# A change to a kernel

A Trainium2 kernel in raw Bass. Each change is traced through the code before it is run; then its result is given, and at the end why.

## The inputs

From the reference program:

~~~python
D_MODEL = 1024
BATCH = 1
SEQ = 256
DEPTH = 2
GRID_W = 64
CTX_LEN = 256
HEAD_DIM = 64
ROPE_THETA = 10000.0
NORM_EPS = 1e-6
NEG_INF = -1e30
A_HEADS = 8
A_KV_HEADS = 2
A_WINDOW = 128
A_BLOCK = 128
B_HEADS = 8
NA_ROWS = 8
NA_COLS = 16
NA_COL_BLOCK = 16
NA_BAND = 32
C_HEADS = 4
C_VDIM = 2 * HEAD_DIM
C_BLOCK = 128
PEER_HEADS = 8
PEER_KEYS = 128
PEER_TOPK = 16
PEER_QDIM = 256
N_EXPERTS = PEER_KEYS * PEER_KEYS
PEER_CHUNK = 128
A_Q_W = A_HEADS * HEAD_DIM
A_KV_W = A_KV_HEADS * HEAD_DIM
B_W = B_HEADS * HEAD_DIM
C_QK_W = C_HEADS * 2 * HEAD_DIM
C_V_W = C_HEADS * C_VDIM
IN_SPLITS = (A_Q_W, A_KV_W, A_KV_W, B_W, B_W, B_W, C_QK_W, C_QK_W, C_V_W, D_MODEL, D_MODEL, D_MODEL)
IN_W = 6912
kernel_name = "hybrid_dit_gqa_natten_diffattn_peer"
_drawn_inputs = setup_inputs
def setup_inputs(seed: int = 0) -> dict:
    key = jax.random.key(seed)
    ks = jax.random.split(key, 24)
    D = D_MODEL
    def nrm(k, shape, s):
        return jax.random.normal(k, shape, jnp.float32) * s
    return {
        "x": nrm(ks[0], (BATCH, SEQ, D), 1.0),
        "c": nrm(ks[1], (BATCH, D), 1.0),
        "ctx": nrm(ks[2], (BATCH, CTX_LEN, D), 1.0),
        "c_ctx": nrm(ks[3], (D,), 1.0),
        "w_mod": nrm(ks[4], (DEPTH, D, 6 * D), 0.5 * D ** -0.5),
        "b_mod": nrm(ks[5], (DEPTH, 6 * D), 0.01),
        "g_norm1": 1.0 + nrm(ks[6], (DEPTH, D), 0.05),
        "g_norm2": 1.0 + nrm(ks[7], (DEPTH, D), 0.05),
        "w_in": nrm(ks[8], (DEPTH, D, IN_W), D ** -0.5),
        "a_sink": nrm(ks[9], (DEPTH, A_HEADS), 0.5),
        "b_rpb": nrm(ks[10], (DEPTH, B_HEADS, 2 * NA_ROWS - 1, 2 * NA_COLS - 1), 0.1),
        "c_lambda": nrm(ks[11], (DEPTH, 4, HEAD_DIM), 0.1),
        "c_subln": 1.0 + nrm(ks[12], (DEPTH, C_V_W), 0.05),
        "w_branch_a": nrm(ks[13], (DEPTH, A_Q_W, D), A_Q_W ** -0.5),
        "w_branch_b": nrm(ks[14], (DEPTH, B_W, D), B_W ** -0.5),
        "w_branch_c": nrm(ks[15], (DEPTH, C_V_W, D), C_V_W ** -0.5),
        "w_out": nrm(ks[16], (DEPTH, D, D), D ** -0.5),
        "peer_wq": nrm(ks[17], (DEPTH, D, PEER_HEADS * PEER_QDIM), D ** -0.5),
        "peer_keys": nrm(ks[18], (DEPTH, PEER_HEADS, 2, PEER_KEYS, PEER_QDIM // 2), (PEER_QDIM // 2) ** -0.5),
        "peer_u": nrm(ks[19], (DEPTH, N_EXPERTS, D), D ** -0.5),
        "peer_v": nrm(ks[20], (DEPTH, N_EXPERTS, D), PEER_HEADS ** -0.5),
        "g_final": 1.0 + nrm(ks[21], (D,), 0.05),
    }
def setup_inputs(seed=0):
    import zlib
    import numpy as np
    out = dict(_drawn_inputs(seed))
    spreads = {}
    factors = {'b_mod': 3.599,
     'g_norm1': 3.926,
     'g_norm2': 2.738,
     'a_sink': 8.0,
     'b_rpb': 8.0,
     'c_lambda': 3.005,
     'c_subln': 4.996}
    for name, (base, spread) in spreads.items():
        noise = np.random.default_rng([zlib.crc32(name.encode()), seed]).standard_normal(out[name].shape)
        drawn = base * np.exp(spread * noise) if base else spread * noise
        out[name] = __import__('jax').numpy.asarray(drawn.astype(out[name].dtype))
    for name, factor in factors.items():
        out[name] = (out[name] * factor).astype(out[name].dtype)
    return out
~~~

## The kernel

This version passes the check below. Parts that the changes do not touch are left out, as marked.

~~~python
import math
from contextlib import ExitStack
import numpy as np
import concourse.bass as bass
from concourse import mybir
P = 128
D = 1024
DC = D // P
N_LAT = 256
N_CTX = 256
T = N_LAT + N_CTX
TT = T // P
DEPTH = 2
GRID_W = 64
HD = 64
KEYS = 128
PH = 8
TOPK = 16
HK = PH * TOPK
# ... lines 20 to 23 left out
RING = 4
BLOCKS = 16
PAIR = BLOCKS * P
MOD_UNITS = 6 * DC
MOD_PAIRS = MOD_UNITS // 2
# ... lines 29 to 38 stand in the diff
ROPED = [k for k, (name, _) in enumerate(UNITS) if name[0] != "b"]
UNIT_AT = {unit: k for k, unit in enumerate(UNITS)}
STREAMS = [[0, 1], [0]]
PASSES = [(0, 1), (0, 0), (1, 0)]
STEPS = [[(l, s, u, qt) for s in STREAMS[l] for u in range(12) for qt in range(2)] for l in range(DEPTH)]
STEP0 = [0, len(STEPS[0])]
BIASED = {}
for _l in range(DEPTH):
# ... lines 47 to 64 stand in the diff
C_COND = C_GF + DC
C_SINK = C_COND + 2 * DC
C_LAM = C_SINK + DEPTH * 8
C_ALL = C_LAM + DEPTH * 4 * HD
# ... lines 69 to 74 stand in the diff
    AX = mybir.AxisListType
    ctx = ExitStack()
    with ctx:
        def sb(name, shape, dt=fp32):
            return ctx.enter_context(nc.sbuf_tensor(name, shape, dt))
        def sem(name):
            return ctx.enter_context(nc.semaphore(name))
# ... lines 82 to 88 stand in the diff
        modc = sb("modc", [P, MOD_UNITS, 2])
        a1 = sb("a1", [P, DC, 2])
# ... lines 91 to 93 left out
        ps = ctx.enter_context(nc.psum_tensor("ps", [P, 8, 512], fp32))
        ident = const[:, K_IDENT:K_IDENT + P]
        ones = const[:, K_ONES:K_ONES + P]
        iota = const[:, K_IOTA:K_IOTA + P]
        rot = const[:, K_ROT:K_ROT + P]
        zero = const[:, K_ZERO:K_ZERO + P]
        cos = const[:, K_COS:K_COS + N_LAT]
# ... lines 101 to 106 stand in the diff
        vb = big[:, o + 512:o + 2560].rearrange("p (t c) -> p t c", t=TT)
        vc = big[:, o + 2560:o + 4608].rearrange("p (t c) -> p t c", t=TT)
# ... lines 109 to 118 left out
        sig = big[:, o + 2048:o + 3072].rearrange("p (b t) -> p b t", b=2)
        prodt = big[:, o + 3072:o + 4096].rearrange("p (b t) -> p b t", b=2)
# ... lines 121 to 126 stand in the diff
        sv = big[:, o:o + 256].rearrange("p (u k) -> p u k", u=16)
        si = big[:, o + 256:o + 512].bitcast(u32).rearrange("p (u k) -> p u k", u=16)
        sif = big[:, o + 512:o + 768].rearrange("p (u k) -> p u k", u=16)
# ... lines 130 to 135 left out
        hot = big[:, o + 4608:o + 6656].rearrange("p (h k i) -> p h k i", h=PH, k=TOPK)
# ... lines 137 to 158 stand in the diff
        lam_ready = sem("lam_ready")
# ... lines 160 to 164 left out
        h_ready = sem("h_ready")
# ... lines 166 to 187 left out
        x_ready = sem("x_ready")
# ... lines 189 to 201 stand in the diff
        w_ready = sem("w_ready")
# ... lines 203 to 209 left out
        def wait_pair(eng, p, i=0):
            eng.wait_ge(arrived[p % RING], i * 16 + 16 * (p // RING + 1))
        def block_of(p, b):
            q = p + b // BLOCKS
            return ring[:, q % RING, (b % BLOCKS) * P:(b % BLOCKS + 1) * P]
        def root_at(n=None, l=None, h=None):
            return (0, 5, 6, 7, 12, 13)[n] if n is not None else (1, 8)[l] + h
# ... lines 217 to 219 left out
        @block.sync
# ... lines 221 to 267 stand in the diff
                    m = n * DC + c
# ... lines 269 to 271 left out
            def proj(l):
                p0 = QKV_AT[l]
# ... lines 274 to 282 left out
                for k, (name, u) in enumerate(UNITS):
                    n = N_LAT if (l == DEPTH - 1 and name[1] == "q") else T
                    if k % 2 == 0:
                        wait_pair(pe, p0 + k // 2)
                    if k == 0:
                        pe.wait_ge(h_ready, (0 if l == 0 else 3) * DC + DC)
# ... lines 289 to 294 left out
                    if k % 2 == 1:
                        pe.wait_ge(proj_done, l * NU + k + 1)
                        pe.sem_inc(released, 1)
# ... lines 298 to 309 left out
                pe.sem_inc(released, 1)
                for w in range(2):
# ... lines 312 to 317 left out
                    for c in range(DC):
                        if c % 4 == 0:
                            wait_pair(pe, q0 + c // 4)
# ... lines 321 to 327 left out
                        if c == 3:
                            last.then_inc(released, 1)
# ... lines 330 to 392 left out
            def head_norm(l):
                n = T if len(STREAMS[l]) == 2 else N_LAT
                for h in range(4):
                    g = 4 * l + h
                    pe.wait_ge(cn_sq, g + 1)
                    mm(ps[:, h, 0:n], ones, sq[:, h % 2, 0:n], start=True, stop=True).then_inc(cn_sum, 1)
            def merge(l):
                n = T if len(STREAMS[l]) == 2 else N_LAT
                p0 = MERGE_AT[l]
                pe.wait_ge(cn_ready, 4 * (l + 1))
                b = 0
                for item in range(6 * DC):
# ... lines 405 to 409 left out
                    count = DC if item % 2 == 0 else 4
                    for c in range(count):
                        if b % BLOCKS == 0:
                            wait_pair(pe, p0 + b // BLOCKS)
                        src = h1[:, c, 0:n] if item % 2 == 0 else yt[:, 4 * branch + c, 0:n]
                        last = mm(ps[:, bank, 0:n], block_of(p0, b), src, start=(c == 0), stop=(c == count - 1))
                        b += 1
                        if b % BLOCKS == 0:
                            if c == count - 1:
                                last.then_inc(merge_done, 1)
                                pe.wait_ge(merge_done, g + 1)
                                pe.sem_inc(released, 1)
                            else:
                                last.then_inc(released, 1)
                        elif c == count - 1:
                            last.then_inc(merge_done, 1)
            def w_out(l):
                n = T if len(STREAMS[l]) == 2 else N_LAT
                p0 = WOUT_AT[l]
                pe.wait_ge(m_ready, DC * (l + 1))
                for j in range(DC):
                    if j % 2 == 0:
                        wait_pair(pe, p0 + j // 2)
# ... lines 433 to 435 left out
                    last.then_inc(wout_done, 1)
# ... lines 437 to 444 stand in the diff
                        wait_pair(pe, p0 + u // 2)
# ... lines 446 to 450 left out
                    last.then_inc(pq_done, 1)
# ... lines 452 to 481 stand in the diff
                            last = mm(ps[:, k, q * ROWS:(q + 1) * ROWS], hot_j[:, k, q, :], hot_i[:, k, q, :],
# ... lines 483 to 486 left out
                    with pe.Fori(1, 16) as i:
                        for k in range(2):
# ... lines 489 to 509 stand in the diff
                        expert_values(0, k - 1)
# ... lines 511 to 529 left out
            pe.wait_ge(inputs_in, 48)
# ... lines 531 to 538 stand in the diff
                merge(l)
# ... lines 540 to 546 left out
        def _(act):
# ... lines 548 to 550 left out
            def link(ins):
                order[0] += 1
                ins.then_inc(act_order, 1)
                act.wait_ge(act_order, order[0])
            def root(at, w):
                act.wait_ge(inverse_ready, at + 1)
                nc.scalar.activation(rstd[:, 0:w], rstd[:, 0:w], ACT.Sqrt).then_inc(root_ready, 1)
            def squares(n):
                need, c0, c1 = norm_x(n)
                if need:
                    act.wait_ge(x_ready, need)
                for c in range(DC):
                    m = n * DC + c
# ... lines 564 to 570 stand in the diff
                    for at, s in enumerate(streams):
                        o = dst[:, c, at * N_LAT:(at + 1) * N_LAT]
                        last = nc.scalar.activation(o, o, ACT.Identity, bias=modc[:, kind * DC + c, s:s + 1])
                    last.then_inc(h_ready, 1)
# ... lines 575 to 577 left out
            for l in range(DEPTH):
                streams = STREAMS[l]
                n = T if len(streams) == 2 else N_LAT
# ... lines 581 to 586 stand in the diff
                    act.wait_ge(proj_done, l * NU + k + 1)
# ... lines 588 to 634 left out
                for r, (pl, s) in enumerate(PASSES):
# ... lines 636 to 638 left out
                    shifts((1, 2, 4)[r], l, 3, [s], h2)
# ... lines 640 to 648 stand in the diff
                                             ACT.Copy).then_inc(pickt_copied, 1)
                    for half in range(HALVES):
                        g0 = (r * HALVES + half) * 32
                        n0 = (r * HALVES + half) * ROWS
                        def copy_gates(i, k):
                            act.wait_ge(hot_used, i * 2 + (g0 + k + 1))
                            nc.scalar.activation(gates[:, :, bass.ds(i * 16 + k * 8, 8)],
# ... lines 656 to 672 stand in the diff
                                             ACT.Copy).then_inc(acc_copied, 1)
            squares(5)
        @block.gpsimd
        def _(pool):
            for l in range(DEPTH):
                for a, b in BIASED.items():
# ... lines 679 to 683 left out
                    elif l > 0:
                        pool.wait_ge(h_ready, 3 * DC + DC)
# ... lines 686 to 691 stand in the diff
            order = [0]
            def link(ins):
                order[0] += 1
                ins.then_inc(dve_order, 1)
                dve.wait_ge(dve_order, order[0])
            def inverse_root(at, src, dst, count):
                link(v.tensor_scalar(dst, src, 1.0 / count, EPS, ALU.mult, ALU.add))
                v.reciprocal(dst, dst).then_inc(inverse_ready, 1)
                dve.wait_ge(root_ready, at + 1)
            def norm(n, gain, streams, dst):
                need, c0, c1 = norm_x(n)
                dve.wait_ge(sq_summed, (n + 1) * DC)
                inverse_root(root_at(n), ps[:, 0, 0:c1 - c0], rstd[:, 0:c1 - c0], D)
                for c in range(DC):
                    for at, s in enumerate(streams):
                        cols = slice(at * N_LAT, (at + 1) * N_LAT)
# ... lines 708 to 710 left out
            def modulation(l):
# ... lines 712 to 717 left out
                last.then_inc(lam_dots, 1)
# ... lines 719 to 727 stand in the diff
                    last = v.scalar_tensor_tensor(dst[:, :, :], modc[:, kind * DC:(kind + 1) * DC, :], 1.0,
                                                  small[:, base + gcol:base + gcol + DC].unsqueeze(2)
                                                  .to_broadcast([P, DC, 2]), ALU.add, ALU.mult)
                last.then_inc(mod_ready, 1)
                dve.wait_ge(mod_ready, l + 1)
# ... lines 733 to 747 left out
            def attention(l):
                steps = STEPS[l]
                sinks = small[:, C_SINK + 8 * l:C_SINK + 8 * (l + 1)]
                def maxima(i):
# ... lines 752 to 769 left out
                    v.tensor_scalar(st[:, 2:4], st[:, 0:2], -1.0, None, ALU.mult).then_inc(max_ready, 1)
                def normalise(i):
# ... lines 772 to 780 left out
                    if u < 8:
                        v.tensor_scalar(p0, p0, st[:, 8:9], None, ALU.mult)
                        v.tensor_scalar(p1, p1, st[:, 9:10], None, ALU.mult).then_inc(prob_ready, 1)
                    else:
                        link(v.tensor_scalar(p1, p1, st[:, 9:10], lam[:, 5:6], ALU.mult, ALU.mult))
                        v.scalar_tensor_tensor(p0, p0, st[:, 8:9], p1, ALU.mult, ALU.add).then_inc(prob_ready, 1)
# ... lines 787 to 810 left out
            def merge(l):
# ... lines 812 to 828 left out
                for j in range(DC):
                    dve.wait_ge(wout_done, DC * l + j + 1)
                    for at, s in enumerate(STREAMS[l]):
                        cols = slice(at * N_LAT, (at + 1) * N_LAT)
# ... lines 833 to 855 left out
            def picks_of(r, tt):
                for q in range(4):
# ... lines 858 to 864 stand in the diff
                link(v.tensor_tensor(cand.rearrange("p h (i j) -> p h i j", i=TOPK), first, second, ALU.add))
# ... lines 866 to 876 left out
                for w in range(2):
                    at = posf[:, w * HK:(w + 1) * HK].rearrange("p (h k) -> p h k", h=PH)
# ... lines 879 to 883 left out
                dve.wait_ge(topexp_ready, 2 * r + tt + 1)
                link(v.tensor_reduce(exs[:, 0:8], ex, AX.X, ALU.add))
                link(v.reciprocal(exs[:, 8:16], exs[:, 0:8]))
                v.tensor_tensor(picks[:, tt, 2, :].rearrange("p (h k) -> p h k", h=PH), ex,
# ... lines 888 to 927 stand in the diff
                    cols = slice(s * N_LAT, (s + 1) * N_LAT)
                    v.scalar_tensor_tensor(x[:, c, cols], ps[:, c // 2, o:o + N_LAT], modc[:, 5 * DC + c, s:s + 1],
                                           x[:, c, cols], ALU.mult, ALU.add).then_inc(x_ready, 1)
# ... lines 931 to 949 left out
def blocks(w):
# ... lines 951 to 967 stand in the diff
            out += [blocks(part[gate][:, cols]), blocks(branch[:, cols])]
# ... lines 969 to 976 stand in the diff
def bias_tiles(rpb):
# ... lines 978 to 1010 left out
def kernel(**inputs):
# ... lines 1012 to 1019 left out
        small += [columns(a["g_norm1"][l]), columns(a["g_norm2"][l]), columns(a["b_mod"][l]), columns(a["c_subln"][l])]
# ... lines 1021 to 1034 stand in the diff
    args = [nc.dram_tensor(name, m.shape, mybir.dt.from_np(m.dtype), kind="ExternalInput").ap()
            for name, m in arrays.items()]
# ... lines 1037 to 1041 left out
~~~

## The check

Each version is built for the chip and then run in the instruction-level simulator with its race detector on. The run must end, and the outputs must be finite and agree with the reference within bounds. A version can fail by a data race, a semaphore race, a deadlock, NaN or inf, wrong values, a read of memory that it has not written, or a refusal by the build. The simulator fills memory that was never written with NaN and refuses most reads of bytes that still belong to an earlier tile.

## Change 1, to the kernel above

~~~diff
--- before.py
+++ after.py
@@ -29,10 +29,10 @@
 QKV_PAIRS = 15
 MERGE_PAIRS = 18
 WOUT_PAIRS = 4
-PQ_PAIRS = 9
+WQ_PAIRS = 8
 HALVES = 2
 ROWS = KEYS // HALVES
-LAYER_PAIRS = MOD_PAIRS + QKV_PAIRS + MERGE_PAIRS + WOUT_PAIRS + PQ_PAIRS
+MOD_GROUPS = 6 * D // 512
 UNITS = ([("aq", u) for u in range(4)] + [("ak", 0)] + [("bq", u) for u in range(4)] + [("bk", u) for u in range(4)]
          + [("cq", u) for u in range(4)] + [("ck", u) for u in range(4)])
 NU = len(UNITS)
@@ -47,18 +47,40 @@
     for _n, (_, _s, _u, _q) in enumerate(STEPS[_l]):
         if _s == 0 and 4 <= _u < 8:
             BIASED[STEP0[_l] + _n] = len(BIASED)
-MOD_AT, QKV_AT, MERGE_AT, WOUT_AT, PQ_AT, UV_AT = [], [], [], {}, {}, {}
-_p = 0
-for _l in range(DEPTH):
-    MOD_AT.append(_p); _p += MOD_PAIRS
-    QKV_AT.append(_p); _p += QKV_PAIRS
-    MERGE_AT.append(_p); _p += MERGE_PAIRS
-    WOUT_AT[_l] = _p; _p += WOUT_PAIRS
-    for _r, (_pl, _ps) in enumerate(PASSES):
-        if _pl == _l:
-            PQ_AT[_r] = _p; _p += PQ_PAIRS
-            UV_AT[_r] = _p; _p += KEYS
-TOTAL_PAIRS = _p
+RUNS, QKV_AT, MERGE_AT, WOUT_AT, WQ_AT, KEYS_AT, UV_AT = [], [], [], [], [], [], []
+MOD_AT = [[], []]
+def _number():
+    at, dram = 0, 0
+    def run(count, experts=None, again=None):
+        nonlocal at, dram
+        RUNS.append((at, count, experts, dram if again is None else again))
+        at += count
+        if experts is None and again is None:
+            dram += count
+        return at - count
+    for half in range(2):
+        MOD_AT[0].append(run(MOD_PAIRS // 2))
+    for l in range(DEPTH):
+        QKV_AT.append(run(QKV_PAIRS))
+        MERGE_AT.append(run(MERGE_PAIRS))
+        WOUT_AT.append(run(WOUT_PAIRS))
+        first = dram
+        for n, stream in enumerate([1, 0] if l == 0 else [0]):
+            again = first if n else None
+            WQ_AT.append(run(WQ_PAIRS, again=again))
+            keys = [run(1, again=None if again is None else again + WQ_PAIRS)]
+            if l == 0 and n == 0:
+                MOD_AT[1].append(run(MOD_PAIRS // 2))
+                keys.append(run(1, again=first + WQ_PAIRS))
+                MOD_AT[1].append(run(MOD_PAIRS // 2))
+            KEYS_AT.append(keys)
+            UV_AT.append(run(KEYS, experts=l))
+    return at, dram
+TOTAL_PAIRS, DRAM_PAIRS = _number()
+def is_experts(p):
+    return any(at <= p < at + KEYS for at in UV_AT)
+def through(p):
+    return sum(is_experts(q) == is_experts(p) for q in range(p + 1))
 C_G1, C_G2, C_BMOD, C_SUBLN = 0, DC, 2 * DC, 2 * DC + MOD_UNITS
 C_LAYER = C_SUBLN + 4
 C_GF = DEPTH * C_LAYER
@@ -69,6 +91,7 @@
 K_IDENT, K_ONES, K_IOTA, K_ROT, K_ZERO, K_COS, K_SIN, K_MASK, K_ALL = 0, 128, 256, 384, 512, 640, 896, 1152, 1664
 def build(nc, x_in, small_in, const_in_dram, bias_in, stream_in, experts_in, out):
     fp32 = mybir.dt.float32
+    fp32r = mybir.dt.float32r
     u32 = mybir.dt.uint32
     ALU = mybir.AluOpType
     ACT = mybir.ActivationFunctionType
@@ -82,7 +105,6 @@
         x = sb("x", [P, DC, T])
         h2 = sb("h2", [P, DC, N_LAT])
         ring = sb("ring", [P, RING, PAIR])
-        big = sb("big", [P, 32768])
         small = sb("small", [P, C_ALL])
         const = sb("const", [P, K_ALL])
         cond = sb("cond", [P, DC, 2])
@@ -101,6 +123,9 @@
         sin = const[:, K_SIN:K_SIN + N_LAT]
         finite = const[:, K_COS:K_COS + 512]
         mask = const[:, K_MASK:K_MASK + 512].rearrange("p (q k) -> p q k", q=2)
+        mod_raw = sb("mod_raw", [P, MOD_UNITS, 2])
+        with nc.sbuf_tensor("att", [P, 31744], fp32) as big:
+            pass
         feat = big[:, 0:NU * T].rearrange("p (u t) -> p u t", u=NU)
         o = NU * T
         va = big[:, o:o + TT * 128].rearrange("p (t c) -> p t c", t=TT)
@@ -121,6 +146,18 @@
         o += 4096
         bias = big[:, o:o + 1024].rearrange("p (b m k) -> p b m k", b=2, m=2)
         mt = big[:, 0:DC * T].rearrange("p (c t) -> p c t", c=DC)
+        big = sb("gate_region", [P, ROWS * N_LAT])
+        pickt = sb("pickt", [P, 3, N_LAT])
+        hots = sb("hots", [P, 3072])
+        wfull = sb("wfull", [P, 2, N_LAT])
+        u_hi = sb("u_hi", [P, 2, D], fp32r)
+        u_lo = sb("u_lo", [P, 2, D], fp32r)
+        v_hi = sb("v_hi", [P, 2, D], fp32r)
+        v_lo = sb("v_lo", [P, 2, D], fp32r)
+        h_hi = sb("h_hi", [P, DC, N_LAT], fp32r)
+        h_lo = sb("h_lo", [P, DC, N_LAT], fp32r)
+        w_hi = sb("w_hi", [P, 2, N_LAT], fp32r)
+        w_lo = sb("w_lo", [P, 2, N_LAT], fp32r)
         gates = big[:, 0:ROWS * N_LAT].rearrange("p (i t) -> p i t", i=ROWS)
         pq = big[:, 0:16 * N_LAT].rearrange("p (u t) -> p u t", u=16)
         o = 16 * N_LAT
@@ -137,22 +174,19 @@
         ex = big[:, o + 6656:o + 6784].rearrange("p (h k) -> p h k", h=PH)
         exs = big[:, o + 6784:o + 6800]
         picks = big[:, o + 6912:o + 7680].rearrange("p (b w k) -> p b w k", b=2, w=3)
-        o = ROWS * N_LAT
-        pickt = big[:, o:o + 768].rearrange("p (w t) -> p w t", w=3)
-        o += 768
-        hot_i = big[:, o:o + 1024].rearrange("p (b q i) -> p b q i", b=2, q=8)
-        o += 1024
-        hot_j = big[:, o:o + 2048].rearrange("p (b q j) -> p b q j", b=2, q=8)
-        o += 2048
-        wts = big[:, o:o + 512].rearrange("p (b t) -> p b t", b=2)
-        o += 512
-        accs = big[:, o:o + 2048].rearrange("p (b d) -> p b d", b=2)
+        hot_i = hots[:, 0:1024].rearrange("p (b q i) -> p b q i", b=2, q=8)
+        hot_j = hots[:, 1024:3072].rearrange("p (b q j) -> p b q j", b=2, q=8)
+        mod_rows = hots[0:2, :]
+        accs = hots[:, 0:2048].rearrange("p (b d) -> p b d", b=2)
         arrived = [sem(f"arrived{i}") for i in range(RING)]
         released = sem("released")
         inputs_in = sem("inputs_in")
         bias_arrived = [sem(f"bias_arrived{i}") for i in range(2)]
         cond_ready = sem("cond_ready")
-        mod_units_done = sem("mod_units_done")
+        mod_group_done = sem("mod_group_done")
+        mod_row_copied = sem("mod_row_copied")
+        mod_cols_done = sem("mod_cols_done")
+        mod_cols_copied = sem("mod_cols_copied")
         mod_ready = sem("mod_ready")
         lam_dots = sem("lam_dots")
         lam_exps = sem("lam_exps")
@@ -189,13 +223,25 @@
         pq_done = sem("pq_done")
         pq_copied = sem("pq_copied")
         keys_done = sem("keys_done")
+        picks_found = sem("picks_found")
         topd_ready = sem("topd_ready")
         topexp_ready = sem("topexp_ready")
         picks_ready = sem("picks_ready")
         pickt_done = sem("pickt_done")
         pickt_copied = sem("pickt_copied")
-        hot_ready = sem("hot_ready")
+        hot_j_ready = sem("hot_j_ready")
+        hot_i_equal = sem("hot_i_equal")
+        hot_i_ready = sem("hot_i_ready")
         hot_used = sem("hot_used")
+        h_hi_ready = sem("h_hi_ready")
+        h_lo_ready = sem("h_lo_ready")
+        u_hi_ready = sem("u_hi_ready")
+        u_lo_ready = sem("u_lo_ready")
+        v_hi_ready = sem("v_hi_ready")
+        v_lo_ready = sem("v_lo_ready")
+        w_full_ready = sem("w_full_ready")
+        w_hi_ready = sem("w_hi_ready")
+        values_done = sem("values_done")
         gates_copied = sem("gates_copied")
         s_done = sem("s_done")
         gelu_done = sem("gelu_done")
@@ -221,47 +267,51 @@
         def _(sp):
             sp.dma_start(small[:, :], small_in).then_inc(inputs_in, 16)
             def load(p, src, i=0):
-                if p >= RING or not isinstance(i, int):
-                    sp.wait_ge(released, i * RING + (p - RING + 1))
+                if p >= RING:
+                    held = p - RING
+                    sp.wait_ge(v_lo_ready if is_experts(held) else released, i * RING + through(held))
                 sp.dma_start(ring[:, p % RING, :], src).then_inc(arrived[p % RING], 16)
-            def load_run(p, count, src):
+            for p, count, experts, first in RUNS:
+                def src(k):
+                    return stream_in[first + k, :, :] if experts is None else experts_in[experts, k, :, :]
                 for k in range(min(count, RING)):
                     load(p + k, src(k))
                 rounds = count // RING
                 if rounds > 1:
-                    with sp.Fori(1, rounds) as i:
+                    with sp.Fori(0, rounds - 1) as i:
                         for k in range(RING):
-                            load(p + k, src(i * RING + k), i)
+                            load(p + RING + k, src(i * RING + RING + k), i)
                 for k in range(max(rounds, 1) * RING, count):
                     load(p + k, src(k))
-            for l in range(DEPTH):
-                def weights(first):
-                    return lambda k: stream_in[l, k + first, :, :]
-                head = MOD_PAIRS + QKV_PAIRS + MERGE_PAIRS + WOUT_PAIRS
-                load_run(MOD_AT[l], head, weights(0))
-                for r, (pl, s) in enumerate(PASSES):
-                    if pl == l:
-                        load_run(PQ_AT[r], PQ_PAIRS, weights(head))
-                        load_run(UV_AT[r], KEYS, lambda k: experts_in[l, k, :, :])
             sp.wait_ge(out_ready, 1)
             sp.dma_start(out, h2[:, :, :]).then_inc(out_stored, 16)
             sp.wait_ge(out_stored, 16)
         @block.tensor
         def _(pe):
             mm = nc.tensor.matmul
-            def mod(l):
-                p0 = MOD_AT[l]
-                with pe.Fori(0, MOD_PAIRS // RING) as i:
-                    for k in range(RING):
-                        wait_pair(pe, p0 + k, i)
-                        for u in range(2):
-                            for c in range(DC):
-                                last = mm(ps[:, 7, bass.ds(i * (4 * RING) + (4 * k + 2 * u), 2)],
-                                          block_of(p0 + k, u * DC + c), cond[:, c, :],
-                                          start=(c == 0), stop=(c == DC - 1))
-                            if u == 0:
-                                last.then_inc(mod_units_done, 1)
-                        last.then_inc(released, 1)
+            def mod(l, half, banks):
+                p0 = MOD_AT[l][half]
+                done = (2 * l + half) * (MOD_GROUPS // 2)
+                for g in range(MOD_GROUPS // 2):
+                    if g >= 2:
+                        pe.wait_ge(mod_row_copied, done + g - 1)
+                    for c in range(DC):
+                        q = p0 + 2 * g + c // 4
+                        if c % 4 == 0:
+                            wait_pair(pe, q)
+                        last = mm(ps[0:2, banks[g % 2], :], cond[:, c, :],
+                                  ring[:, q % RING, (c % 4) * 512:(c % 4 + 1) * 512],
+                                  start=(c == 0), stop=(c == DC - 1))
+                        if c == 3:
+                            last.then_inc(released, 1)
+                    last.then_inc(mod_group_done, 1)
+                    pe.wait_ge(mod_group_done, done + g + 1)
+                    pe.sem_inc(released, 1)
+                pe.wait_ge(mod_row_copied, done + MOD_GROUPS // 2)
+                for u in range(MOD_UNITS // 2):
+                    last = nc.tensor.transpose(ps[:, banks[0], 2 * u:2 * u + 2], mod_rows[:, u * P:(u + 1) * P],
+                                               ident[0:2, 0:2])
+                last.then_inc(mod_cols_done, 1)
             def sums(n):
                 _, c0, c1 = norm_x(n)
                 for c in range(DC):
@@ -437,8 +487,15 @@
                     if j % 2 == 1:
                         pe.wait_ge(wout_done, DC * l + j + 1)
                         pe.sem_inc(released, 1)
+            def key_scores(r, tt, p):
+                wait_pair(pe, p)
+                for u in range(16):
+                    last = mm(ps[:, 4 * (1 - tt) + u // 4, (u % 4) * P:(u % 4 + 1) * P],
+                              pq[:, u, tt * P:(tt + 1) * P], block_of(p, u), start=True, stop=True)
+                    if u % 4 == 3:
+                        last.then_inc(keys_done, 1)
             def peer(r):
-                p0 = PQ_AT[r]
+                p0 = WQ_AT[r]
                 pe.wait_ge(h_ready, (1, 2, 4)[r] * DC + DC)
                 for u in range(16):
                     if u % 2 == 0:
@@ -452,30 +509,34 @@
                     if u % 2 == 1:
                         pe.wait_ge(pq_done, 16 * r + u + 1)
                         pe.sem_inc(released, 1)
-                wait_pair(pe, p0 + 8)
                 pe.wait_ge(pq_copied, 16 * (r + 1))
-                for tt in range(2):
-                    for u in range(16):
-                        last = mm(ps[:, 4 * (1 - tt) + u // 4, (u % 4) * P:(u % 4 + 1) * P],
-                                  pq[:, u, tt * P:(tt + 1) * P], block_of(p0 + 8, u), start=True, stop=True)
-                        if u % 4 == 3:
-                            last.then_inc(keys_done, 1)
+                key_scores(r, 0, KEYS_AT[r][0])
+                if len(KEYS_AT[r]) == 2:
+                    pe.wait_ge(keys_done, 8 * r + 4)
+                    pe.sem_inc(released, 1)
+                    mod(1, 0, (0, 1))
+                    pe.wait_ge(mod_cols_copied, 3)
+                key_scores(r, 1, KEYS_AT[r][-1])
                 pe.wait_ge(keys_done, 8 * (r + 1))
                 pe.sem_inc(released, 1)
+                if len(KEYS_AT[r]) == 2:
+                    pe.wait_ge(picks_found, 2 * r + 1)
+                    mod(1, 1, (5, 6))
                 for tt in range(2):
                     pe.wait_ge(picks_ready, 2 * r + tt + 1)
                     for w in range(3):
                         last = nc.tensor.transpose(ps[:, 4 * (1 - tt), w * P:(w + 1) * P], picks[:, tt, w, :], ident)
                     last.then_inc(pickt_done, 1)
                 pe.wait_ge(pickt_copied, 2 * (r + 1))
+                pe.wait_ge(h_lo_ready, r + 1)
                 for b in range(4):
                     mm(ps[:, 4 + b, :], zero, finite, start=True, stop=False)
                 for half in range(HALVES):
                     g0 = (r * HALVES + half) * 32
                     n0 = (r * HALVES + half) * ROWS
-                    q0 = UV_AT[r] + half * ROWS
                     def gate_group(i, k):
-                        pe.wait_ge(hot_ready, i * 2 + (g0 + k + 1))
+                        pe.wait_ge(hot_j_ready, i * 2 + (g0 + k + 1))
+                        pe.wait_ge(hot_i_ready, i * 2 + (g0 + k + 1))
                         if not isinstance(i, int) or g0 + k >= 2:
                             pe.wait_ge(gates_copied, i * 2 + (g0 + k - 1))
                         for q in range(8):
@@ -489,21 +550,26 @@
                             gate_group(i, k)
                     pe.wait_ge(gates_copied, g0 + 32)
                     def expert_scores(i, k):
-                        wait_pair(pe, q0 + k, i)
+                        pe.wait_ge(u_lo_ready, i * 4 + (n0 + k + 1))
                         if not isinstance(i, int) or n0 + k >= 4:
-                            pe.wait_ge(w_ready, i * 4 + (n0 + k - 3))
+                            pe.wait_ge(w_full_ready, i * 4 + (n0 + k - 3))
                         for c in range(DC):
-                            last = mm(ps[:, k, 0:N_LAT], block_of(q0 + k, c), h2[:, c, :],
-                                      start=(c == 0), stop=(c == DC - 1))
+                            cols = slice(c * P, (c + 1) * P)
+                            mm(ps[:, k, 0:N_LAT], u_hi[:, k % 2, cols], h_hi[:, c, :], start=(c == 0), stop=False)
+                            mm(ps[:, k, 0:N_LAT], u_hi[:, k % 2, cols], h_lo[:, c, :], start=False, stop=False)
+                            last = mm(ps[:, k, 0:N_LAT], u_lo[:, k % 2, cols], h_hi[:, c, :],
+                                      start=False, stop=(c == DC - 1))
                         last.then_inc(s_done, 1)
                     def expert_values(i, k):
+                        pe.wait_ge(v_lo_ready, i * 4 + (n0 + k + 1))
                         pe.wait_ge(w_ready, i * 4 + (n0 + k + 1))
                         for tt in range(2):
-                            for d in range(2):
-                                last = mm(ps[:, 4 + 2 * tt + d, :], wts[:, k % 2, tt * P:(tt + 1) * P],
-                                          ring[:, (q0 + k) % RING, D + 512 * d:D + 512 * (d + 1)],
-                                          start=False, stop=False)
-                        last.then_inc(released, 1)
+                            toks = slice(tt * P, (tt + 1) * P)
+                            for w, v in ((w_hi, v_hi), (w_hi, v_lo), (w_lo, v_hi)):
+                                for d in range(2):
+                                    last = mm(ps[:, 4 + 2 * tt + d, :], w[:, k % 2, toks],
+                                              v[:, k % 2, 512 * d:512 * (d + 1)], start=False, stop=False)
+                        last.then_inc(values_done, 1)
                     expert_scores(0, 0)
                     for k in range(1, 4):
                         expert_scores(0, k)
@@ -531,8 +597,11 @@
             pe.wait_ge(cond_ready, 1)
             n = 0
             for l in range(DEPTH):
-                mod(l)
                 sums((0, 3)[l])
+                if l == 0:
+                    mod(0, 0, (6, 7))
+                    pe.wait_ge(mod_cols_copied, 1)
+                    mod(0, 1, (6, 7))
                 proj(l)
                 attention(l)
                 head_norm(l)
@@ -564,7 +633,23 @@
                     if m >= 2:
                         act.wait_ge(sq_summed, m - 1)
                     nc.scalar.activation(sq[:, c % 2, 0:c1 - c0], x[:, c, c0:c1], ACT.Square).then_inc(sq_ready, 1)
-                root(root_at(n), c1 - c0)
+                if n:
+                    root(root_at(n), c1 - c0)
+            def mod_half(l, half, banks):
+                done = (2 * l + half) * (MOD_GROUPS // 2)
+                for g in range(MOD_GROUPS // 2):
+                    act.wait_ge(mod_group_done, done + g + 1)
+                    if g == 0 and done:
+                        act.wait_ge(mod_cols_done, 2 * l + half)
+                    nc.scalar.activation(mod_rows[:, g * 512:(g + 1) * 512], ps[0:2, banks[g % 2], :], ACT.Copy)\
+                        .then_inc(mod_row_copied, 1)
+                act.wait_ge(mod_cols_done, 2 * l + half + 1)
+                first = half * MOD_UNITS // 2
+                if l and half == 0:
+                    act.wait_ge(mod_ready, l)
+                nc.scalar.activation(mod_raw[:, first:first + MOD_UNITS // 2, :],
+                                     ps[:, banks[0], 0:MOD_UNITS].rearrange("p (u s) -> p u s", s=2),
+                                     ACT.Copy).then_inc(mod_cols_copied, 1)
             def shifts(n, l, kind, streams, dst):
                 for c in range(DC):
                     act.wait_ge(scaled, n * DC + c + 1)
@@ -581,6 +666,10 @@
                 act.wait_ge(lam_dots, l + 1)
                 nc.scalar.activation(lam[:, 2:4], lam[:, 0:2], ACT.Exp).then_inc(lam_exps, 1)
                 squares((0, 3)[l])
+                if l == 0:
+                    mod_half(0, 0, (6, 7))
+                    mod_half(0, 1, (6, 7))
+                    root(root_at(0), T)
                 shifts((0, 3)[l], l, 0, [0, 1], h1)
                 for k, (name, u) in enumerate(UNITS):
                     w = N_LAT if (l == DEPTH - 1 and name[1] == "q") else T
@@ -640,9 +729,33 @@
                     for u in range(16):
                         act.wait_ge(pq_done, 16 * r + u + 1)
                         nc.scalar.activation(pq[:, u, :], ps[:, u % 4, 0:N_LAT], ACT.Copy).then_inc(pq_copied, 1)
-                    for tt in range(2):
+                    act.wait_ge(h_ready, (1, 2, 4)[r] * DC + DC)
+                    nc.scalar.activation(h_hi[:, :, :], h2[:, :, :], ACT.Copy).then_inc(h_hi_ready, 1)
+                    def split_u(i, m):
+                        wait_pair(act, UV_AT[r] + m, i)
+                        if not isinstance(i, int) or r * KEYS + m >= 2:
+                            act.wait_ge(s_done, i * 4 + (r * KEYS + m - 1))
+                        nc.scalar.activation(u_hi[:, m % 2, :], ring[:, (UV_AT[r] + m) % RING, 0:D], ACT.Copy)\
+                            .then_inc(u_hi_ready, 1)
+                    def split_v(i, m):
+                        if not isinstance(i, int) or r * KEYS + m >= 2:
+                            act.wait_ge(values_done, i * 4 + (r * KEYS + m - 1))
+                        nc.scalar.activation(v_hi[:, m % 2, :], ring[:, (UV_AT[r] + m) % RING, D:2 * D], ACT.Copy)\
+                            .then_inc(v_hi_ready, 1)
+                    def pick_exps(tt):
                         act.wait_ge(topd_ready, 2 * r + tt + 1)
                         nc.scalar.activation(ex, tv, ACT.Exp).then_inc(topexp_ready, 1)
+                    if len(KEYS_AT[r]) == 2:
+                        mod_half(1, 0, (0, 1))
+                        pick_exps(0)
+                        mod_half(1, 1, (5, 6))
+                    split_u(0, 0)
+                    split_u(0, 1)
+                    split_v(0, 0)
+                    if len(KEYS_AT[r]) == 1:
+                        pick_exps(0)
+                    pick_exps(1)
+                    for tt in range(2):
                         act.wait_ge(pickt_done, 2 * r + tt + 1)
                         nc.scalar.activation(pickt[:, :, tt * P:(tt + 1) * P],
                                              ps[:, 4 * (1 - tt), 0:3 * P].rearrange("p (w t) -> p w t", w=3),
@@ -656,17 +769,26 @@
                                                  ps[:, k, :].rearrange("p (q i) -> p i q", q=8),
                                                  ACT.Copy).then_inc(gates_copied, 1)
                         if half:
-                            act.wait_ge(w_ready, n0)
+                            act.wait_ge(w_full_ready, n0)
                         for k in range(2):
                             copy_gates(0, k)
                         with act.Fori(1, 16) as i:
                             for k in range(2):
                                 copy_gates(i, k)
-                        with act.Fori(0, ROWS // 4) as i:
+                        def tile(i, k, left=KEYS):
+                            act.wait_ge(s_done, i * 4 + (n0 + k + 1))
+                            nc.scalar.activation(ps[:, k, 0:N_LAT], ps[:, k, 0:N_LAT], ACT.Gelu)\
+                                .then_inc(gelu_done, 1)
+                            m = half * ROWS + k
+                            if left > 2:
+                                split_u(i, m + 2)
+                            if left > 1:
+                                split_v(i, m + 1)
+                        with act.Fori(0, ROWS // 4 - 1) as i:
                             for k in range(4):
-                                act.wait_ge(s_done, i * 4 + (n0 + k + 1))
-                                nc.scalar.activation(ps[:, k, 0:N_LAT], ps[:, k, 0:N_LAT], ACT.Gelu)\
-                                    .then_inc(gelu_done, 1)
+                                tile(i, k)
+                        for k in range(4):
+                            tile(ROWS // 4 - 1, k, 4 - k if half == HALVES - 1 else KEYS)
                     act.wait_ge(acc_done, r + 1)
                     for b in range(4):
                         nc.scalar.activation(accs[:, b // 2, (b % 2) * 512:(b % 2 + 1) * 512], ps[:, 4 + b, :],
@@ -686,6 +808,20 @@
                     u = b % 8
                     pool.dma_start(bias[:, b % 2, :, :], bias_in[l, u // 2, u % 2, :, :, :])\
                         .then_inc(bias_arrived[b % 2], 16)
+                for r, (pl, s) in enumerate(PASSES):
+                    if pl != l:
+                        continue
+                    for half in range(HALVES):
+                        g0 = (r * HALVES + half) * 32
+                        def weigh(i, k):
+                            pool.wait_ge(hot_i_equal, i * 2 + (g0 + k + 1))
+                            gate = pickt[:, 2, bass.ds(i * 16 + k * 8, 8)]
+                            nc.gpsimd.tensor_tensor(hot_i[:, k, :, :], hot_i[:, k, :, :],
+                                                    gate.unsqueeze(2).to_broadcast([P, 8, ROWS]), ALU.mult)\
+                                .then_inc(hot_i_ready, 1)
+                        with pool.Fori(0, 16) as i:
+                            for k in range(2):
+                                weigh(i, k)
         @block.vector
         def _(dve):
             v = nc.vector
@@ -719,9 +855,8 @@
                 dve.wait_ge(lam_exps, l + 1)
                 link(v.tensor_tensor(lam[:, 4:5], lam[:, 3:4], lam[:, 2:3], ALU.subtract))
                 v.tensor_scalar(lam[:, 5:6], lam[:, 4:5], -LAM_INIT[l], None, ALU.add).then_inc(lam_ready, 1)
-                dve.wait_ge(mod_units_done, MOD_PAIRS * (l + 1))
-                dve.wait_ge(released, MOD_AT[l] + MOD_PAIRS)
-                link(v.tensor_tensor(modc[:, :, :], ps[:, 7, 0:2 * MOD_UNITS].rearrange("p (u s) -> p u s", s=2),
+                dve.wait_ge(mod_cols_copied, 2 * (l + 1))
+                link(v.tensor_tensor(modc[:, :, :], mod_raw[:, :, :],
                                      small[:, base + C_BMOD:base + C_BMOD + MOD_UNITS].unsqueeze(2)
                                      .to_broadcast([P, MOD_UNITS, 2]), ALU.add))
                 for kind, gcol, dst in ((1, C_G1, a1), (4, C_G2, a2)):
@@ -858,7 +993,7 @@
                     dve.wait_ge(keys_done, 8 * r + 4 * tt + q + 1)
                 srcs = [ps[:, 4 * (1 - tt) + u // 4, (u % 4) * P:(u % 4 + 1) * P] for u in range(16)]
                 top16(srcs, [sv[:, u, :] for u in range(16)], [si[:, u, :] for u in range(16)])
-                v.tensor_copy(sif, si)
+                v.tensor_copy(sif, si).then_inc(picks_found, 1)
                 sides = sv.rearrange("p (h w) k -> p h w k", w=2)
                 first = sides[:, :, 0, :].unsqueeze(3).to_broadcast([P, PH, TOPK, TOPK])
                 second = sides[:, :, 1, :].unsqueeze(2).to_broadcast([P, PH, TOPK, TOPK])
@@ -888,40 +1023,66 @@
                                 exs[:, 8:16].unsqueeze(2).to_broadcast([P, PH, TOPK]), ALU.mult)\
                     .then_inc(picks_ready, 1)
             def peer(r, l, s):
+                dve.wait_ge(h_hi_ready, r + 1)
+                v.tensor_tensor(h_lo[:, :, :], h2[:, :, :], h_hi[:, :, :], ALU.subtract).then_inc(h_lo_ready, 1)
+                def split_u(i, m):
+                    dve.wait_ge(u_hi_ready, i * 4 + (r * KEYS + m + 1))
+                    v.tensor_tensor(u_lo[:, m % 2, :], ring[:, (UV_AT[r] + m) % RING, 0:D], u_hi[:, m % 2, :],
+                                    ALU.subtract).then_inc(u_lo_ready, 1)
+                def split_v(i, m):
+                    dve.wait_ge(v_hi_ready, i * 4 + (r * KEYS + m + 1))
+                    v.tensor_tensor(v_lo[:, m % 2, :], ring[:, (UV_AT[r] + m) % RING, D:2 * D], v_hi[:, m % 2, :],
+                                    ALU.subtract).then_inc(v_lo_ready, 1)
                 for tt in range(2):
                     picks_of(r, tt)
+                split_u(0, 0)
+                split_u(0, 1)
+                split_v(0, 0)
                 dve.wait_ge(pickt_copied, 2 * (r + 1))
                 for half in range(HALVES):
                     g0 = (r * HALVES + half) * 32
                     n0 = (r * HALVES + half) * ROWS
-                    q0 = UV_AT[r] + half * ROWS
                     def rows(i, k):
                         if not isinstance(i, int) or g0 + k >= 2:
                             dve.wait_ge(hot_used, i * 2 + (g0 + k - 1))
-                        for q in range(8):
-                            t = i * 16 + (k * 8 + q)
-                            v.tensor_scalar(hot_j[:, k, q, :], iota, pickt[:, 1, bass.ds(t, 1)], None, ALU.is_equal)
-                            last = v.tensor_scalar(hot_i[:, k, q, :], iota[:, half * ROWS:(half + 1) * ROWS],
-                                                   pickt[:, 0, bass.ds(t, 1)], pickt[:, 2, bass.ds(t, 1)],
-                                                   ALU.is_equal, ALU.mult)
-                        last.then_inc(hot_ready, 1)
+                        toks = bass.ds(i * 16 + k * 8, 8)
+                        v.tensor_tensor(hot_i[:, k, :, :],
+                                        iota[:, half * ROWS:(half + 1) * ROWS].unsqueeze(1).to_broadcast([P, 8, ROWS]),
+                                        pickt[:, 0, toks].unsqueeze(2).to_broadcast([P, 8, ROWS]),
+                                        ALU.is_equal).then_inc(hot_i_equal, 1)
+                        v.tensor_tensor(hot_j[:, k, :, :], iota.unsqueeze(1).to_broadcast([P, 8, KEYS]),
+                                        pickt[:, 1, toks].unsqueeze(2).to_broadcast([P, 8, KEYS]),
+                                        ALU.is_equal).then_inc(hot_j_ready, 1)
                     for k in range(2):
                         rows(0, k)
                     with dve.Fori(1, 16) as i:
                         for k in range(2):
                             rows(i, k)
                     dve.wait_ge(gates_copied, g0 + 32)
-                    def weigh(i, k):
-                        dve.wait_ge(gelu_done, i * 4 + (n0 + k + 1))
-                        if not isinstance(i, int) or k >= 2:
-                            dve.wait_ge(released, i * 4 + (q0 + k - 1))
-                        v.tensor_tensor(wts[:, k % 2, :], ps[:, k, 0:N_LAT], gates[:, i * 4 + k, :], ALU.mult)\
+                    def tile(i, k, left=KEYS):
+                        n = n0 + k
+                        dve.wait_ge(gelu_done, i * 4 + (n + 1))
+                        v.tensor_tensor(wfull[:, k % 2, :], ps[:, k, 0:N_LAT], gates[:, i * 4 + k, :], ALU.mult)\
+                            .then_inc(w_full_ready, 1)
+                        if not isinstance(i, int) or n >= 2:
+                            dve.wait_ge(values_done, i * 4 + (n - 1))
+                        dve.wait_ge(w_full_ready, i * 4 + (n + 1))
+                        v.tensor_copy(w_hi[:, k % 2, :], wfull[:, k % 2, :]).then_inc(w_hi_ready, 1)
+                        dve.wait_ge(w_hi_ready, i * 4 + (n + 1))
+                        v.tensor_tensor(w_lo[:, k % 2, :], wfull[:, k % 2, :], w_hi[:, k % 2, :], ALU.subtract)\
                             .then_inc(w_ready, 1)
+                        m = half * ROWS + k
+                        if left > 2:
+                            split_u(i, m + 2)
+                        if left > 1:
+                            split_v(i, m + 1)
                     for k in range(4):
-                        weigh(0, k)
-                    with dve.Fori(1, ROWS // 4) as i:
+                        tile(0, k)
+                    with dve.Fori(1, ROWS // 4 - 1) as i:
                         for k in range(4):
-                            weigh(i, k)
+                            tile(i, k)
+                    for k in range(4):
+                        tile(ROWS // 4 - 1, k, 4 - k if half == HALVES - 1 else KEYS)
                 for c in range(DC):
                     dve.wait_ge(outt_done, DC // 2 * r + c // 2 + 1)
                     o = (c % 2) * 256
@@ -951,17 +1112,22 @@
     return w.reshape(-1, P, P).transpose(1, 0, 2)
 def head_order():
     return np.concatenate([np.arange(h * HD, (h + 1) * HD) for u in range(4) for h in (u, u + 4)])
-def weight_stream(w_mod, w_in, wa, wb, wc, w_out, wq, keys):
+def wide(w):
+    n = w.shape[1] // 512
+    return w.reshape(DC, P, n, 4, P).transpose(1, 2, 0, 3, 4).reshape(P, n * DC * 4, P)
+def pairs(parts):
+    whole = np.concatenate(parts, axis=1)
+    return whole.reshape(P, -1, BLOCKS * P).transpose(1, 0, 2)
+def weight_stream(w_in, wa, wb, wc, w_out, wq, keys):
     at = np.concatenate([[0], np.cumsum(IN_SPLITS)])
     part = [w_in[:, at[i]:at[i + 1]] for i in range(len(IN_SPLITS))]
     part[0] = part[0][:, head_order()]
     wa = wa[head_order(), :]
-    out = [blocks(w_mod[:, u * P:(u + 1) * P]) for u in range(MOD_UNITS)]
     which = {"aq": 0, "ak": 1, "bq": 3, "bk": 4, "cq": 6, "ck": 7}
-    out += [blocks(part[which[name]][:, u * P:(u + 1) * P]) for name, u in UNITS]
+    out = [blocks(part[which[name]][:, u * P:(u + 1) * P]) for name, u in UNITS]
     out.append(blocks(part[2]))
     for i in (5, 8):
-        out.append(part[i].reshape(DC, P, 4, P).transpose(1, 0, 2, 3).reshape(P, 4 * DC, P))
+        out.append(wide(part[i]))
     for j in range(DC):
         cols = slice(j * P, (j + 1) * P)
         for gate, branch in ((9, wa), (10, wb), (11, wc)):
@@ -969,8 +1135,7 @@
     out += [blocks(w_out[:, j * P:(j + 1) * P]) for j in range(DC)]
     out += [blocks(wq[:, u * P:(u + 1) * P]) for u in range(16)]
     out.append(keys.reshape(16, KEYS, P).transpose(2, 0, 1))
-    whole = np.concatenate(out, axis=1)
-    return np.ascontiguousarray(whole.reshape(P, -1, BLOCKS * P).transpose(1, 0, 2))
+    return pairs(out)
 def expert_pairs(u, v):
     ut = u.reshape(DEPTH, KEYS, KEYS, DC, P).transpose(0, 1, 4, 3, 2).reshape(DEPTH, KEYS, P, D)
     return np.concatenate([ut, v.reshape(DEPTH, KEYS, KEYS, D)], axis=3)
@@ -1021,14 +1186,17 @@
     small += [columns(a["g_final"]), np.stack([columns(a["c"][0]), columns(a["c_ctx"])], axis=2).reshape(P, 2 * DC)]
     sinks = a["a_sink"].reshape(DEPTH, 2, 4).transpose(0, 2, 1).reshape(1, DEPTH * 8)
     small += [np.repeat(sinks, P, axis=0), np.repeat(a["c_lambda"].reshape(1, -1), P, axis=0)]
+    mods = [pairs([wide(w)]) for w in a["w_mod"]]
+    layers = [weight_stream(*[a[n][l] for n in (
+        "w_in", "w_branch_a", "w_branch_b", "w_branch_c", "w_out", "peer_wq", "peer_keys")]) for l in range(DEPTH)]
+    stream = np.concatenate([mods[0], layers[0], mods[1], layers[1]], axis=0)
+    assert stream.shape[0] == DRAM_PAIRS
     arrays = {
         "x_in": x,
         "small_in": np.ascontiguousarray(np.concatenate(small, axis=1)),
         "const_in": constants(),
         "bias_in": bias_tiles(a["b_rpb"]),
-        "stream_in": np.stack([weight_stream(*[a[n][l] for n in (
-            "w_mod", "w_in", "w_branch_a", "w_branch_b", "w_branch_c", "w_out", "peer_wq", "peer_keys")])
-            for l in range(DEPTH)]),
+        "stream_in": stream,
         "experts_in": expert_pairs(a["peer_u"], a["peer_v"]),
     }
     nc = bacc.Bacc("TRN2", target_bir_lowering=False, num_devices=1)
~~~

### Trace

1. Diff, in order.
- Numbering: `RUNS`, `WQ_AT`, `KEYS_AT`, split `MOD_AT`, `is_experts`, `through`.
- SBUF: `big` becomes scoped `att` (31744 words), overlaid by `gate_region`, `pickt`, `hots`, `wfull`, and the fp32r hi/lo tiles. `mod_raw` is new.
- Semaphores: modulation, hot, hi/lo, `w_full_ready` and `values_done` are new.
- SP: expert slots are freed by `v_lo_ready`, others by `released`.
- PE: row modulation in banks 6,7 / 0,1 / 5,6; `key_scores`; three fp32r products.
- ACT: `mod_half`, `h_hi`, `split_u`, `split_v`, `tile`, peeled last trip.
- Pool: `weigh` on `hot_i`.
- DVE: low halves, broadcast one-hots, `tile`.
- Host: `wide`, `pairs`, one stream.

2. Stream numbering. Dram order is 24 mod pairs, then 15+18+4+8+1 = 46 for layer 0, 12+12 mod, then layer 1. The second key load uses `first + WQ_PAIRS`, the same keys. This matches `[mods[0], layers[0], mods[1], layers[1]]`. A run of 15 loads 0..3, then `Fori(0, 2)` loads 4..11, then 12..14. The held pair inside the loop is `p + k`, and `through(held) + i * RING` counts one kind only. Numbering is consistent.

3. Could an expert slot be refilled too early? `v_lo` of m is issued by DVE after `u_lo` of m, and each waits for ACT's high copy. `v_lo_ready` m+1 therefore covers all four readers.

4. Space. The overlay ends at 16384+768+3072+512+4·2048+2·2048+2·512 = 34048 words, 136192 bytes, against 131072 before; with `mod_raw` the growth is 5504 bytes. Printed others: x 16384, h2 8192, ring 32768, small 688·4 = 2752, const 6656, cond 64 (two columns × 8 words), modc 384, a1 64 make 67264. The sum with both is 136192+384+67264 = 203840, under about 212,800 by about 9,000. Lines 91 to 93 are left out; small tiles would fit that room, though this cannot be fully formed.

5. Modulation. Six groups of 512 fill 3072 columns of `mod_rows`. Group g waits `mod_row_copied` at `done + g - 1`, so its bank's earlier group was copied. 24 transposes write columns 0..47, read as `0:MOD_UNITS`. The next half's row copies wait `mod_cols_done`. `mod_cols_copied` 1 and 3 guard the PE. Does bank 5 or 6 collide with DVE's top16 of tt=0? `pe.wait_ge(picks_found, 2 * r + 1)` follows those reads.

6. Could `mod_rows`, laid over `att`, be hit by `yt` in layer 0? `root(root_at(0), T)` comes after both halves on ACT, and the norm needs `root_ready`. That orders it. In layer 1 modulation, `mod_ready` guards `mod_raw`, and `lam_exps` at 2 guards `modc`.

7. One-hots. DVE writes `hot_i`, Pool multiplies after `hot_i_equal`, PE waits both ready semaphores, and DVE's reuse waits `hot_used`. Pool touches SBUF only, which is legal for it. Bias for layer 1 overlaps `h_hi` but waits `h_ready` 32, after pass 1.

8. Steady expert trips, pass 0, half 0. On ACT at i=14, k=3: gelu of tile 59, then `split_u(14, 5)` for tile 61, then `split_v(14, 4)` for tile 60. Here i is a register, so `act.wait_ge(values_done, i * 4 + (r * KEYS + m - 1))` gives 56+3 = 59: tile 58's values are finished before `v_hi[:, 0]` is rewritten. Good.

9. The peeled trip. `tile(ROWS // 4 - 1, k, ...)` passes i=15 as a Python int. For k=0, m=0 and `split_v(15, 1)` prepares tile 61. Its guard is `if not isinstance(i, int) or r * KEYS + m >= 2`. With r=0 and m=1 this is False or (1 >= 2), so no wait is emitted. The needed wait would be 60+0 = 60, tile 59's values complete.

10. Does another wait close it? `v_hi[:, 1]` last held tile 59. ACT at tile 60 has waited `s_done` 61 twice (gelu, then `split_u(15, 2)`, where m=2 keeps its wait: 60+1 = 61). `s_done` 61 is tile 60's scores. The printed PE order is `expert_scores(0, k)` followed by `expert_values(0, k - 1)`, so tile 59's values follow tile 60's scores. The latest `values_done` bound held by ACT is 59, tile 58. `w_full_ready` bounds on PE reach only tile 56 for those scores. Nothing orders PE's reads of `v_hi[:, 1]` for tile 59 before ACT's write for 61. The loop body at the PE is partly unprinted, but its prologue shows this stagger.

11. DVE has the same hole. In `tile(15, k)` with n0=0, `if not isinstance(i, int) or n >= 2` is false for k=0 and 1. For k=0, `w_hi[:, 0]` needs `values_done` 59; DVE took `v_hi_ready` 61 in tile 59, which carries ACT's wait of 59, so that closes. For k=1, `w_hi[:, 1]` needs 60. The `v_hi_ready` taken in tile 60 comes from ACT's unguarded copy, and `u_hi_ready` carries only `s_done`. `v_lo[:, 1]` for tile 61 is likewise written with no order against tile 59's values.

12. Other trips. For half 1, m is at least 65 and n at least 64, so the waits stand; passes 1 and 2 have `r * KEYS` of 128 or more. The fault is confined to pass 0, half 0, last trip. The missing waits cannot cause a deadlock. The other waits resolve: `split_v(m+1)` needs values of m-1, whose inputs come from tiles m-1 and m-2.

13. Legality of fp32r: each operand of the fp32r matmuls is written by ACT or DVE as fp32r, both of which write SBUF. The dropped lo·lo product is small. The Trainium skill does not say how a builder treats fp32r rounding, so a refusal is only a residual risk.

14. Weighing: the unordered write of `v_hi[:, 1]` for tile 61 against PE's reads for tile 59 exists in every build and comes first, before `v_lo[:, 1]` and `w_hi[:, 1]`. A race detector that goes by ordering should report it. Wrong values would be only a consequence. The forecast is a data race.

Verdict before the run: it fails with a data race (chance of passing: 6 in 100).

### Result

The version failed with a data race.

~~~text
RaceCondition: Single-core race (core 0)
WRITE(v_hi) without proper synchronization with prior op READ(v_hi) which is DVE instruction #1144, but this WRITE is only synchronized with DVE instructions through #1143.
Prior Instruction I-10976 : DVE TensorTensor wait:S[v_hi_ready]>=R[DVE_tmp_10952] out=[dt.float32r@v_lo_set+1024:[[2048, 128], [1, 1024]]] in=[dt.float32@ring_set+5120:[[8192, 128], [1, 1024]], dt.float32r@v_hi_set+1024:[[2048, 128], [1, 1024]]] op=AluOpType.subtract  update:S[v_lo_ready]++1
Current Instruction I-8167 : ACT Activation out=[dt.float32r@v_hi_set+1024:[[2048, 128], [1, 1024]]] in=[dt.float32@ring_set+1024:[[8192, 128], [1, 1024]], 0, 1, 0] func=ActivationFunctionType.Copy  update:S[v_hi_ready]++1
~~~

## Trying a fix

Steps 9 to 11 found it. ACT's I-8167, with no wait, reads `ring_set+1024` and writes `v_hi_set+1024`: tile 61. DVE's #1144 (I-10976), reading `ring_set+5120`, is tile 59's `v_lo` subtract. Both guards must count `i * 4`; `values_done` 60 covers that read and PE's.

~~~diff
--- before.py
+++ after.py
@@ -739,5 +739,5 @@
                             .then_inc(u_hi_ready, 1)
                     def split_v(i, m):
-                        if not isinstance(i, int) or r * KEYS + m >= 2:
+                        if not isinstance(i, int) or i * 4 + r * KEYS + m >= 2:
                             act.wait_ge(values_done, i * 4 + (r * KEYS + m - 1))
                         nc.scalar.activation(v_hi[:, m % 2, :], ring[:, (UV_AT[r] + m) % RING, D:2 * D], ACT.Copy)\
@@ -1065,5 +1065,5 @@
                         v.tensor_tensor(wfull[:, k % 2, :], ps[:, k, 0:N_LAT], gates[:, i * 4 + k, :], ALU.mult)\
                             .then_inc(w_full_ready, 1)
-                        if not isinstance(i, int) or n >= 2:
+                        if not isinstance(i, int) or i * 4 + n >= 2:
                             dve.wait_ge(values_done, i * 4 + (n - 1))
                         dve.wait_ge(w_full_ready, i * 4 + (n + 1))
~~~

In the peeled trip ACT now waits for `values_done` 60 before tile 61's `v_hi`, and DVE for 59 and 60 before `w_hi`. PE reaches 60 after tile 60's scores, from splits and weights already issued, so no cycle forms. `split_u` starts at m=2 there and keeps its wait. Nothing grows in space. What remains is a second fault in half 1, passes 1 and 2 or the overlay in layer 1, or a wrong value at the end; a pass is more likely. Chance of passing: 82 in 100.

The patched version passed the check.

The pass confirms that waiting for `values_done` 60 clears the reported race and that nothing hidden behind it fails; the patched version was not run on a chip. The `split_v` hunk cures the fault, giving up only the unordered start of tile 61's copy. "Both guards must count `i * 4`" is false for DVE: `gelu_done` 61 and 62 likely already order the `w_hi` writes through PE's stagger, and that hunk was not tested alone. `split_u` has the same guard, harmless at `m` 2 and up.

## Why change 1 failed

The rule, from the message and the code, is that an overwrite must be ordered after every earlier read of the same bytes, whichever engine made it. Before the change only the first trip of DVE's loops was peeled, with index 0. There `k` alone counted the earlier tiles of the half, so DVE's guard `if not isinstance(i, int) or k >= 2:` in `weigh` was right. PE read the experts straight from `ring`, whose slots were refilled only after `released`. The skill's overview calls unsynchronised access by independent engines a real hazard, so a chip could compute wrong values (not run).

The trace in hindsight. Step 9 decided it: the missing wait for 60 on tile 61's `v_hi[:, 1]` copy. Step 10 followed only PE's reads; the message names DVE's subtract for tile 59, which the same missing wait leaves open.

Step 11 is false in "For k=1, `w_hi[:, 1]` needs 60. The `v_hi_ready` taken in tile 60 comes from ACT's unguarded copy", as a claim that `w_hi` is open. DVE's tile 61 first waits `gelu_done` 62, hence scores of 61, which follow values of 59 on PE in the printed stagger; the Trainium skill's page on TensorE says matmuls complete in order. Its `v_lo[:, 1]` hole is real (not run alone), and the patched version closes it through `v_hi_ready`. Step 14 repeats the false claim where it lists `w_hi[:, 1]` among the unordered writes. Steps 10 and 11, and the fix's statement that PE reaches 60 after tile 60's scores, rest on the partly unprinted PE loop. The result settles step 13's doubt about a build refusal.

To carry over. When the last trip of a hardware loop is peeled with a Python integer index, evaluate every "first use" guard with that index; a test that looks only at the offset inside the trip can drop waits that are needed. Then list every engine that reads the buffer, not only the final consumer.
